# A change to a kernel

A Trainium2 kernel in raw Bass. Each change is traced through the code before it is run; then its result is given, and at the end why.

## The inputs

From the reference program:

~~~python
D_MODEL = 2048
BATCH = 1
SEQ = 256
DEPTH = 2
D_MIX = D_MODEL
D_POOL = D_MIX // 2
POOL_WINDOWS = (2, 4, 8, 16)
N_POOL_GROUPS = len(POOL_WINDOWS)
POOL_C = D_POOL // N_POOL_GROUPS
N_HEADS = 8
NOPE_DIM = 128
ROPE_DIM = 64
V_DIM = 128
D_ATT = N_HEADS * V_DIM
Q_LORA = D_MODEL // 4
KV_LORA = D_MODEL // 4
ROPE_THETA = 10000.0
Q_BLOCK = 128
D_IN = D_POOL + Q_LORA + KV_LORA + ROPE_DIM
D_FF = 5632
CONV_W = 3
PLE_DIM = 256
EPS = 1e-6
kernel_name = 'hybrid_pool_mla_convffn_ple'
_drawn_inputs = setup_inputs
def setup_inputs(seed: int = 0) -> dict:
    key = jax.random.key(seed)
    ks = jax.random.split(key, 24)
    f32 = jnp.float32
    def nrm(k, shape, fan_in):
        return jax.random.normal(k, shape, f32) * (fan_in ** -0.5)
    def gain(k, shape):
        return 1.0 + 0.02 * jax.random.normal(k, shape, f32)
    return {
        'x': jax.random.normal(ks[0], (BATCH, SEQ, D_MODEL), f32),
        'p': jax.random.normal(ks[1], (DEPTH, BATCH, SEQ, PLE_DIM), f32),
        'positions': jnp.broadcast_to(jnp.arange(SEQ, dtype=jnp.int32), (BATCH, SEQ)),
        'norm_mix_g': gain(ks[2], (DEPTH, D_MODEL)),
        'w_in': nrm(ks[3], (DEPTH, D_MODEL, D_IN), D_MODEL),
        'pool_w': nrm(ks[4], (DEPTH, N_POOL_GROUPS, POOL_C, POOL_C), POOL_C),
        'pool_scale': gain(ks[5], (DEPTH, D_POOL)),
        'q_norm_g': gain(ks[6], (DEPTH, Q_LORA)),
        'w_uq': nrm(ks[7], (DEPTH, Q_LORA, N_HEADS * (NOPE_DIM + ROPE_DIM)), Q_LORA),
        'kv_norm_g': gain(ks[8], (DEPTH, KV_LORA)),
        'w_ukv': nrm(ks[9], (DEPTH, KV_LORA, N_HEADS * (NOPE_DIM + V_DIM)), KV_LORA),
        'w_out': nrm(ks[10], (DEPTH, D_MIX, D_MODEL), D_MIX),
        'norm_ffn_g': gain(ks[11], (DEPTH, D_MODEL)),
        'w_up': nrm(ks[12], (DEPTH, D_MODEL, 2 * D_FF), D_MODEL),
        'conv_w': nrm(ks[13], (DEPTH, CONV_W, D_FF), CONV_W),
        'conv_b': 0.01 * jax.random.normal(ks[14], (DEPTH, D_FF), f32),
        'w_down': nrm(ks[15], (DEPTH, D_FF, D_MODEL), D_FF),
        'norm_ple_g': gain(ks[16], (DEPTH, D_MODEL)),
        'w_ple': nrm(ks[17], (DEPTH, PLE_DIM, D_MODEL), PLE_DIM),
        'w_ple_gate': nrm(ks[18], (DEPTH, D_MODEL, D_MODEL), D_MODEL),
        'final_norm_g': gain(ks[19], (D_MODEL,)),
    }
def setup_inputs(seed=0):
    import zlib
    import numpy as np
    out = dict(_drawn_inputs(seed))
    spreads = {}
    factors = {'norm_mix_g': 3.844,
     'pool_scale': 3.944,
     'q_norm_g': 8.0,
     'kv_norm_g': 8.0,
     'norm_ffn_g': 3.499,
     'conv_b': 8.0,
     'norm_ple_g': 8.0,
     'final_norm_g': 2.917}
    for name, (base, spread) in spreads.items():
        noise = np.random.default_rng([zlib.crc32(name.encode()), seed]).standard_normal(out[name].shape)
        drawn = base * np.exp(spread * noise) if base else spread * noise
        out[name] = __import__('jax').numpy.asarray(drawn.astype(out[name].dtype))
    for name, factor in factors.items():
        out[name] = (out[name] * factor).astype(out[name].dtype)
    return out
~~~

## The kernel

This version passes the check below. Parts that the changes do not touch are left out, as marked.

~~~python
from contextlib import ExitStack
import numpy as np
import concourse.bass as bass
from concourse import mybir
P = 128
F32 = mybir.dt.float32
F32R = mybir.dt.float32r
I32 = mybir.dt.int32
ACT = mybir.ActivationFunctionType
ALU = mybir.AluOpType
POOL_WINDOWS = (2, 4, 8, 16)
HEADS, NOPE, ROPE, VDIM = 8, 128, 64, 128
THETA = 10000.0
EPS = 1e-6
# ... lines 15 to 21 stand in the diff
DVE_REDUCED = 18
BLK = 512
T_BANKS = 4
def layer_plan(d_model, d_ff):
    n_blk = d_model // BLK
    units = d_ff // BLK
    kt = d_model // P
    per_block = kt // 4
    c, chunk = 0, {}
    for name, n in (("cq", per_block), ("ckv", per_block), ("kr", 1), ("pool", 2 * per_block), ("uq", 3),
                    ("ukv", 4), ("poolw", 2), ("out", n_blk * per_block), ("ffn", units * 3 * per_block),
# ... lines 33 to 36 left out
    for name, n in (("cq", 1), ("ckv", 1), ("kr", 1), ("pool", 2), ("qrope", 1), ("qnope", 2), ("knope", 2),
                    ("v", 2), ("poolw", 2), ("out", n_blk), ("ffn", units * (2 + n_blk)), ("ple", 2 * n_blk)):
# ... lines 39 to 54 left out
    for i in range(2):
        last[block["poolw"] + i] = 2 * (chunk["poolw"] + i)
# ... lines 57 to 76 left out
def build(nc, x, p, positions, norm_mix_g, w_in, pool_w, pool_scale, q_norm_g, w_uq, kv_norm_g, w_ukv,
          w_out, norm_ffn_g, w_up, conv_w, conv_b, w_down, norm_ple_g, w_ple, w_ple_gate, final_norm_g, out):
    L, D, _ = w_in.shape
    S = x.shape[1]
# ... lines 81 to 84 left out
    TT = S // P
    plan = layer_plan(D, D_FF)
    N_BLK, UNITS, KT = plan["n_blk"], plan["units"], plan["kt"]
    CH, BL, JB = plan["chunk"], plan["block"], plan["job"]
    CHUNKS, BLOCKS, JOBS = plan["chunks"], plan["blocks"], plan["jobs"]
    LKT = LORA // P
# ... lines 91 to 93 left out
    assert CHUNKS % RAW_SLOTS == 0 and 2 * CHUNKS % HALF_SLOTS == 0 and 12 % RAW_SLOTS == 0
# ... lines 95 to 97 left out
    G_MIX, G_FFN, G_PLE = 0, KT, 2 * KT
    POOL_S = 3 * KT
# ... lines 100 to 103 left out
    G_KV = G_Q + LKT
    N_PRM = G_KV + LKT
    ROWS_G = 3 * KT + PKT
    with ExitStack() as ctx:
        def sb(name, shape, dt=F32, scope=ctx):
            return scope.enter_context(nc.sbuf_tensor(name, shape, dt))
        def sem(name):
            return ctx.enter_context(nc.semaphore(name))
        raw = sb("raw", [P, RAW_SLOTS, CHUNK])
        w_hi = sb("w_hi", [P, HALF_SLOTS, HALF], F32R)
        w_lo = sb("w_lo", [P, HALF_SLOTS, HALF], F32R)
        xa = (sb("xa_hi", [P, KT, S], F32R), sb("xa_lo", [P, KT, S], F32R))
        xb = (sb("xb_hi", [P, KT, S], F32R), sb("xb_lo", [P, KT, S], F32R))
        h = sb("h", [P, TT, D])
        ident = sb("ident", [P, P])
        mask = sb("mask", [P, 2 * P])
        band_hi = sb("band_hi", [P, len(POOL_WINDOWS), 3 * P], F32R)
        band_lo = sb("band_lo", [P, len(POOL_WINDOWS), 16], F32R)
# ... lines 122 to 128 stand in the diff
        rstd = {n: sb(f"rstd_{n}", [P, TT]) for n in ("mix", "q", "kv", "ffn", "ple", "final")}
        part = sb("part", [P, TT, 2])
        mean = sb("mean", [P, TT])
        consts = sb("consts", [P, 5, TT])
        C_D, C_LORA, C_EPS, C_POWER, C_HALF = range(5)
        mx = sb("mx", [P, 2, TT])
        nmx = sb("nmx", [P, 2, TT])
        psums = sb("psums", [P, 2, TT])
        prec = sb("prec", [P, 2, TT])
        with ExitStack() as scope:
            rows_g = sb("rows_g", [ROWS_G, L, P], scope=scope)
            rows_c = [sb(f"rows_c{i}", [2 * FKT, L, P], scope=scope) for i in range(2)]
# ... lines 141 to 145 left out
            ang = sb("ang", [P, TT, ROPE // 2], scope=scope)
            turns = sb("turns", [P, 2, TT, ROPE // 2], scope=scope)
            red = sb("red", [P, 2, TT, ROPE // 2], scope=scope)
            table_word = sb("table_word", [P, 1], scope=scope)
            sq_x = sb("sq_x", [P, TT, N_BLK - 1, BLK], scope=scope)
        with ExitStack() as scope:
            with ExitStack() as early:
                lat = sb("lat", [P, 2, TT, BLK], scope=early)
                kr_tok = sb("kr_tok", [P, TT, P], scope=early)
# ... lines 155 to 169 stand in the diff
            gate_tok = sb("gate_tok", [P, TT, BLK], scope=scope)
            up_tok = sb("up_tok", [P, TT, BLK], scope=scope)
            conv = sb("conv", [P, 4, S], scope=scope)
            sig = sb("sig", [P, 4, S], scope=scope)
# ... lines 174 to 180 stand in the diff
        with ExitStack() as scope:
            fin_g = sb("fin_g", [P, D], scope=scope)
        acc = [ctx.enter_context(nc.psum_tensor(f"acc{i}", [P, 2, BLK], F32)) for i in range(2)]
        tps = ctx.enter_context(nc.psum_tensor("tps", [P, T_BANKS, BLK], F32))
        raw_landed = [sem(f"raw_landed{i}") for i in range(RAW_SLOTS)]
        slot_seen = sem("slot_seen")
        scores_seen = sem("scores_seen")
        hi_done = sem("hi_done")
        lo_done = sem("lo_done")
        w_used = sem("w_used")
# ... lines 191 to 206 left out
        prm_ready = sem("prm_ready")
# ... lines 208 to 219 left out
        upool_hi = sem("upool_hi")
# ... lines 221 to 238 left out
        g_hi = sem("g_hi")
        g_lo = sem("g_lo")
# ... lines 241 to 246 left out
        HJ = KT // 2
        def half_of(m):
            return m % HALF_SLOTS
        def block_ready(eng, l, b, v=None):
            base = l * (2 * CHUNKS) if v is None else l * (2 * CHUNKS) + v * 24
            eng.wait_ge(w_used, base + (HALF_SLOTS + LAST[b] + 1))
        def scalar_of(col):
            return prm[:, col:col + 1]
        block = ctx.enter_context(nc.Block())
        @block.sync
        def _(sp):
            def load(l, c, pieces):
                slot = c % RAW_SLOTS
                sp.wait_ge(lo_done, 2 * CHUNKS * l + 2 * c + 2)
                sp.sem_inc(slot_seen, 1)
                src, width, shape = pieces
                dst = raw[:, slot, 0:width]
                if shape is not None:
                    dst = dst.rearrange("p (a b) -> p a b", b=shape)
                sp.dma_start(dst, src).then_inc(raw_landed[slot], 16)
            def rows(w, l, k0, nk, cols, n):
                view = w.rearrange("l (k p) n -> l p k n", p=P)
                return view[bass.ds(l, 1), :, bass.ds(k0, nk), bass.ds(cols, n)].rearrange("l p k n -> p (l k) n")
            def square(w, l, k4, col):
                return rows(w, l, 4 * k4, 4, col, BLK), CHUNK, BLK
            def heads_cols(w, l, width, k0, nk, c0, n):
                view = w.rearrange("l (p k) (h c) -> l p (k h) c", k=LKT, c=width)
                return view[bass.ds(l, 1), :, HEADS * k0:HEADS * (k0 + nk), c0:c0 + n].rearrange(
                    "l p k n -> p (l k) n")
            for i, g in enumerate((norm_mix_g, norm_ffn_g, norm_ple_g)):
                sp.dma_start(rows_g[KT * i:KT * (i + 1)], g.rearrange("l (k p) -> k l p", p=P)).then_inc(
# ... lines 278 to 280 left out
            with sp.Fori(0, L) as l:
                c = CH["cq"]
                for col in (D_POOL, D_POOL + LORA):
                    for k in range(KT // 4):
                        load(l, c, square(w_in, l, k, col))
                        c += 1
                load(l, c, (rows(w_in, l, 0, KT, D_POOL + 2 * LORA, ROPE), KT * ROPE, ROPE))
                c += 1
                for col in (0, BLK):
                    for k in range(KT // 4):
# ... lines 291 to 300 left out
                for i in range(2):
                    src = pool_w[bass.ds(l, 1), 2 * i:2 * i + 2].rearrange("l g (k p) n -> p (l g k) n", p=P)
# ... lines 303 to 308 left out
                def gate_up(l, u, c):
                    for col in (0, D_FF):
                        for k in range(KT // 4):
# ... lines 312 to 314 left out
                def load_at(l, c, u12, pieces):
                    slot = c % RAW_SLOTS
                    sp.wait_ge(lo_done, 2 * CHUNKS * l + 2 * u12 + 2 * c + 2)
                    sp.sem_inc(slot_seen, 1)
# ... lines 319 to 322 left out
                with sp.Fori(1, UNITS) as u:
                    u12 = (u - 1) * 12
                    n = c
                    for col in (0, D_FF):
                        for k in range(KT // 4):
# ... lines 328 to 332 left out
                c += 12 * (UNITS - 1)
                for j in range(N_BLK):
                    load(l, c, (rows(w_down, l, 4 * (UNITS - 1), 4, j * BLK, BLK), CHUNK, BLK))
                    c += 1
                for i in range(2):
                    load(l, c, (rows(w_ple, l, 0, 2, i * 2 * BLK, 2 * BLK), CHUNK, 2 * BLK))
                    c += 1
                    for j in (2 * i, 2 * i + 1):
                        for k in range(KT // 4):
                            load(l, c, square(w_ple_gate, l, k, j * BLK))
                            c += 1
                assert c == CHUNKS
            for c in range(AHEAD // 2):
                sp.wait_ge(lo_done, 2 * CHUNKS * L + 2 * c + 2)
                sp.sem_inc(raw_landed[c % RAW_SLOTS], 16)
# ... lines 348 to 353 left out
        def _(pool):
            n = [0]
            def step(ins):
                n[0] += 1
                ins.then_inc(pool_setup, 1)
            def after():
                pool.wait_ge(pool_setup, n[0])
            step(pool.memset(ident[:, :], 0.0))
            step(pool.memset(mask[:, :], 0.0))
            for i, value in enumerate((1.0 / D, 1.0 / LORA, EPS, -0.5, 0.5)):
                step(pool.memset(consts[:, i, :], value))
            step(pool.iota(inv_cnt[:, :], [[1, 16]], base=1, channel_multiplier=0,
                           allow_small_or_imprecise_dtypes=True))
            after()
            step(pool.affine_select(out=ident[:, :], in_=ident[:, :], compare_op=ALU.not_equal, fill=1.0,
                                    base=0, pattern=[[-1, P]], channel_multiplier=1))
            step(pool.affine_select(out=mask[:, P:2 * P], in_=mask[:, P:2 * P], compare_op=ALU.is_ge,
                                    fill=MASKED, base=0, pattern=[[-1, P]], channel_multiplier=1))
# ... lines 372 to 376 left out
            for i in range(ROPE // 2):
                f = np.float32(1.0) / np.power(np.float32(THETA), np.float32(2 * i) / np.float32(ROPE))
                step(pool.memset(inv_freq[:, i:i + 1], float(f)))
# ... lines 380 to 390 left out
            for g, w in enumerate(POOL_WINDOWS):
                step(pool.memset(band[:, g, :], 1.0 / w))
            after()
            pool.wait_ge(dve_setup, 1)
            for g, w in enumerate(POOL_WINDOWS):
                step(pool.tensor_copy(band[:, g, 0:w], inv_cnt[:, 0:w]))
            after()
            for g, w in enumerate(POOL_WINDOWS):
                for c0, cn in ((0, 2 * P), (2 * P, P)):
                    b = band[:, g, c0:c0 + cn]
                    step(pool.affine_select(out=b, in_=b, compare_op=ALU.is_ge, fill=0.0, base=0,
                                            pattern=[[1, cn]], channel_multiplier=-1))
                    after()
                    step(pool.affine_select(out=b, in_=b, compare_op=ALU.is_ge, fill=0.0, base=w - 1,
                                            pattern=[[-1, cn]], channel_multiplier=1))
            after()
            for g in range(len(POOL_WINDOWS)):
                for c0 in (0, 2 * P):
                    step(pool.tensor_tensor(band[:, g, c0:c0 + P], band[:, g, c0:c0 + P], ident[:, :],
                                            ALU.subtract))
            after()
            step(pool.tensor_copy(band_hi[:, :, :], band[:, :, :]))
            after()
            step(pool.tensor_tensor(band_lo[:, :, :], band[:, :, 0:16], band_hi[:, :, 0:16].bitcast(F32),
                                    ALU.subtract))
            assert n[0] == POOL_SETUP
            pool.wait_ge(x_sq, steps)
            def factor(done, src, dst, n_terms, step0, halved=False):
# ... lines 419 to 430 left out
                ins = pool.tensor_tensor(dst[:, :], mean[:, :], consts[:, C_POWER, :], ALU.pow)
                if halved:
                    ins.then_inc(rstd_step, 1)
                    pool.wait_ge(rstd_step, step0 + k + 3)
                    ins = pool.tensor_tensor(dst[:, :], dst[:, :], consts[:, C_HALF, :], ALU.mult)
# ... lines 436 to 438 left out
            pool.sem_inc(rstd_done, 1)
            with pool.Fori(0, L) as l:
                pool.wait_ge(sq_done, TT * (3 * N_BLK * l + 2))
                factor(5 * l + 0, sumsq[:, :, :], rstd["mix"], C_D, STEPS * l)
                pool.wait_ge(sq_lat_done, 2 * TT * l + TT)
                factor(5 * l + 1, sumsq_lat[:, 0, :], rstd["q"], C_LORA, STEPS * l + 4)
                pool.wait_ge(sq_lat_done, 2 * TT * l + 2 * TT)
                factor(5 * l + 2, sumsq_lat[:, 1, :], rstd["kv"], C_LORA, STEPS * l + 6)
                pool.wait_ge(sq_done, TT * (3 * N_BLK * l + N_BLK + 2))
                factor(5 * l + 3, sumsq[:, :, :], rstd["ffn"], C_D, STEPS * l + 8)
# ... lines 449 to 454 stand in the diff
            pool.dma_start(fin_g[:, :], final_norm_g.rearrange("(o n) -> o n", o=1).broadcast_to([P, D])).then_inc(
                fin_landed, 16)
            pool.wait_ge(sq_done, TT * (3 * N_BLK * L + 2))
            factor(5 * L, sumsq[:, :, :], rstd["final"], C_D, STEPS * L)
        @block.scalar
        def _(act):
            copy = nc.scalar.activation
            x_v = x.rearrange("o (t p) n -> p (o t) n", p=P)
            def load_x(j):
# ... lines 464 to 469 left out
            for c0, g in ((G_Q, q_norm_g), (G_KV, kv_norm_g)):
                act.dma_start(prm_all[:, 0:L, c0:c0 + LKT], g.rearrange("l (p k) -> p l k", k=LKT)).then_inc(
# ... lines 472 to 474 left out
            def split(l, m):
                c = m // 2
                act.wait_ge(raw_landed[c % RAW_SLOTS], l * (CHUNKS // RAW_SLOTS * 16) + (c // RAW_SLOTS * 16 + 16))
                act.wait_ge(w_used, l * (2 * CHUNKS) + m + 1)
                copy(w_hi[:, half_of(m), :], raw[:, c % RAW_SLOTS, (m % 2) * HALF:(m % 2 + 1) * HALF],
# ... lines 480 to 483 left out
            act.sem_inc(sq_done, TT)
# ... lines 485 to 496 left out
            def squares(l, j, number):
                act.wait_ge(h_ready, 3 * N_BLK * l + N_BLK + number)
                for t in range(TT):
                    act.wait_ge(sq_done, TT * (3 * N_BLK * l + number) + t + 1)
                    copy(sq_h[:, t, :], h[:, t, j * BLK:(j + 1) * BLK], ACT.Square,
# ... lines 502 to 504 left out
            with act.Fori(0, L) as l:
                act.wait_ge(prm_ready, l + 1)
                mix_job = lambda i: gained(l, JB["mix"] + i, xa, 2 * i, G_MIX + 2 * i, hT_hi)
# ... lines 508 to 553 left out
                def pooled(i):
                    b = BL["pool"] + i
                    block_ready(act, l, b)
                    for t in range(TT):
                        copy(up_[0][:, t, :], acc[b % 2][:, t, :], ACT.Copy,
                             scale=rstd["mix"][:, t:t + 1]).then_inc(upool_hi, 1)
# ... lines 560 to 572 left out
                def qk(b, kt, number=None):
                    if number is None:
# ... lines 575 to 577 left out
                    for k in range(2):
                        whole(l, b, k, xa[0][:, kt + 2 * k:kt + 2 * k + 2, :].rearrange("p a b -> p (a b)"), qk_hi)
# ... lines 580 to 602 left out
                def pool_rows(n):
                    b = BL["poolw"] + n
# ... lines 605 to 635 left out
                def out_job(j):
                    for i in (2 * j, 2 * j + 1):
                        norm_job(JB["ffn_norm"], i, xa, G_FFN)
# ... lines 639 to 650 left out
                def split_u(l, v, m):
                    c = m // 2
                    act.wait_ge(raw_landed[c % RAW_SLOTS],
                                l * (CHUNKS // RAW_SLOTS * 16) + v * (12 // RAW_SLOTS * 16)
                                + (c // RAW_SLOTS * 16 + 16))
                    act.wait_ge(w_used, l * (2 * CHUNKS) + v * 24 + (m + 1))
                    copy(w_hi[:, half_of(m), :], raw[:, c % RAW_SLOTS, (m % 2) * HALF:(m % 2 + 1) * HALF],
                         ACT.Copy).then_inc(hi_done, 1)
                def unit(l, u, v, with_down):
                    m0 = 2 * CH["ffn"] + (16 if with_down else 0)
# ... lines 661 to 671 left out
                    if with_down:
                        go(0, 2)
                        at_block(-1)
                        act.wait_ge(g_done, UNITS * l + u)
                        copy(gt[0][:, :, :], conv[:, :, :], ACT.Copy).then_inc(g_hi, 1)
# ... lines 677 to 681 left out
                    act.wait_ge(conv_done, UNITS * l + u + 1)
                    copy(sig[:, :, :], conv[:, :, :], ACT.Tanh, scale=0.5).then_inc(tanh_done, 1)
# ... lines 684 to 688 left out
                with act.Fori(1, UNITS) as u:
                    unit(l, u, u - 1, True)
                act.wait_ge(g_done, UNITS * l + UNITS)
                copy(xa[0][:, 0:4, :], conv[:, :, :], ACT.Copy).then_inc(g_hi, 1)
                d0 = 2 * (CHUNKS - plan["n_blk"] * 4 - 2 - N_BLK)
# ... lines 694 to 742 left out
                steps(l, e0 + 32, e0 + 34)
                gate_tanh(3)
            squares(L, N_BLK - 1, 0)
        @block.vector
        def _(dve):
            n = [0]
            def step(ins):
                n[0] += 1
                ins.then_inc(dve_setup, 1)
# ... lines 752 to 758 stand in the diff
            step(dve.reciprocal(inv_cnt[:, :], inv_cnt[:, :]))
            for i in range(2):
                step(dve.memset(krt[i][ROPE:P, 0, :].bitcast(F32), 0.0))
                step(dve.memset(krt[i][0:ROPE, 1, :].bitcast(F32), 0.0))
            dve.wait_ge(pos_landed, 16)
            step(dve.tensor_copy(pos_f[:, :], pos_i[:, :]))
            after()
            dve.wait_ge(pool_setup, 10 + ROPE // 2)
            for t in range(TT):
                step(dve.tensor_scalar(ang[:, t, :], inv_freq[:, :], pos_f[:, t:t + 1], None, ALU.mult))
            after()
            for i in range(2):
                step(dve.tensor_scalar(turns[:, i], ang[:, :, :], float(1.0 / (2.0 * np.pi)), 0.25 * i, ALU.mult,
# ... lines 772 to 774 left out
            step(dve.tensor_scalar(turns[:, :], turns[:, :], magic, None, ALU.add))
            after()
            step(dve.tensor_scalar(turns[:, :], turns[:, :], magic, None, ALU.subtract))
            after()
            parts = [6.28125]
            parts.append(float(np.float32(np.float64(2 * np.pi - parts[0]) // 2.0 ** -20 * 2.0 ** -20)))
            parts.append(float(np.float32(2 * np.pi - parts[0] - parts[1])))
            for i in range(2):
                step(dve.scalar_tensor_tensor(red[:, i], turns[:, i], -parts[0], ang[:, :, :], ALU.mult, ALU.add))
            after()
            for c in parts[1:]:
                step(dve.scalar_tensor_tensor(red[:, :], turns[:, :], -c, red[:, :], ALU.mult, ALU.add))
                after()
            step(dve.tensor_scalar(red[:, 1], red[:, 1], float(np.pi / 2), None, ALU.add))
# ... lines 789 to 802 stand in the diff
                    base = l * (2 * CHUNKS)
                else:
                    base = l * (2 * CHUNKS) + v * 24
                dve.wait_ge(hi_done, base + (m + 1))
                dve.wait_ge(w_used, base + (m + 1))
                dve.tensor_tensor(w_lo[:, half_of(m), :], raw[:, c % RAW_SLOTS, (m % 2) * HALF:(m % 2 + 1) * HALF],
                                  w_hi[:, half_of(m), :].bitcast(F32), ALU.subtract).then_inc(lo_done, 1)
            def steps(l, a, b):
                for m in range(a, b):
                    split(l, m + AHEAD)
            split(0, 0)
            split(0, 1)
            def lo(dst, src, hi, gain=None):
                if gain is None:
                    return dve.tensor_tensor(dst, src, hi.bitcast(F32), ALU.subtract)
                return dve.scalar_tensor_tensor(dst, src, gain, hi.bitcast(F32), ALU.mult, ALU.subtract)
            def gained(l, job, dst, kt, gain, hi_sem, value):
                dve.wait_ge(hi_sem, value)
                for i in range(2):
                    ins = lo(dst[1][:, kt + i, :], tps[:, job % T_BANKS, i * S:(i + 1) * S], dst[0][:, kt + i, :],
                             scalar_of(gain + i))
                ins.then_inc(t_done, 1)
            with dve.Fori(0, L) as l:
                dve.wait_ge(prm_ready, l + 1)
                mix_job = lambda i: gained(l, JB["mix"] + i, xa, 2 * i, G_MIX + 2 * i, hT_hi, 3 * HJ * l + i + 1)
# ... lines 828 to 857 left out
                dve.tensor_tensor(o1, o1, kr_tmp[:, 0], ALU.subtract)
# ... lines 859 to 864 left out
                lo(krt[1][0:ROPE, 0, :], bank[0:ROPE], krt[0][0:ROPE, 0, :])
                lo(krt[1][ROPE:P, 1, :], bank[ROPE:P], krt[0][ROPE:P, 1, :]).then_inc(t_done, 1)
# ... lines 867 to 869 left out
                def pooled(i):
                    b = BL["pool"] + i
                    for t in range(TT):
                        dve.wait_ge(upool_hi, 2 * TT * l + TT * i + t + 1)
                        lo(up_[1][:, t, :], acc[b % 2][:, t, :], up_[0][:, t, :],
                           rstd["mix"][:, t:t + 1]).then_inc(acc_free[b % 2], 1)
                def diffs(i):
                    for k in range(2):
# ... lines 878 to 881 left out
                        lo(two(xb[1]), tps[:, job % T_BANKS, :], two(xb[0])).then_inc(t_done, 1)
# ... lines 883 to 890 left out
                for t in range(TT):
                    q = acc[b % 2][:, t, :].rearrange("p (h c) -> p h c", c=ROPE)
                    o = qr_tok[:, t, :].rearrange("p (h c) -> p h c", c=ROPE)
                    tmp = [qr_tmp[:, i, :].rearrange("p (h c) -> p h c", c=half) for i in range(2)]
# ... lines 895 to 902 left out
                    dve.tensor_tensor(o1, o1, tmp[0], ALU.subtract).then_inc(qr_step, 1)
# ... lines 904 to 907 left out
                def qk(b, kt, number):
                    for k in range(2):
                        dve.wait_ge(qk_hi, 8 * l + number + k + 1)
                        two = lambda x: x[:, kt + 2 * k:kt + 2 * k + 2, :].rearrange("p a b -> p (a b)")
                        lo(two(xa[1]), acc[b % 2][:, k, :], two(xa[0])).then_inc(acc_free[b % 2], 1)
# ... lines 913 to 920 left out
                for i in range(2):
# ... lines 922 to 924 left out
                    lo(two(qrt[1]), tps[:, job % T_BANKS, :], two(qrt[0])).then_inc(t_done, 1)
                steps(l, 44, 46)
                for i in range(2):
                    b = BL["v"] + i
                    for t in range(TT):
                        dve.wait_ge(v_hi, 4 * l + 2 * i + t + 1)
                        lo(v[1][:, t, i * BLK:(i + 1) * BLK], acc[b % 2][:, t, :],
                           v[0][:, t, i * BLK:(i + 1) * BLK]).then_inc(acc_free[b % 2], 1)
                steps(l, 46, 48)
                def pool_rows(n):
                    b = BL["poolw"] + n
                    for i in range(4):
# ... lines 937 to 939 left out
                        ins = lo(xb[1][:, kt, :], acc[b % 2][:, i // 2, (i % 2) * S:(i % 2 + 1) * S],
# ... lines 941 to 943 left out
                for i in range(HEADS + 2):
                    k = i % 2
                    if i < HEADS:
                        bank = tps[:, JS[i] % T_BANKS]
                        dve.wait_ge(t_ready, JOBS * l + JS[i] + 1)
                        dve.sem_inc(scores_seen, 1)
# ... lines 950 to 959 left out
                    if i >= 2:
                        dve.wait_ge(y_hi, HEADS * l + i - 1)
                        lo(xb[1][:, PKT + i - 2, :], tps[:, JY[i - 2] % T_BANKS, 0:S],
                           xb[0][:, PKT + i - 2, :]).then_inc(t_done, 1)
                    if 1 <= i <= HEADS:
                        dve.wait_ge(pt_hi, HEADS * l + i)
                        lo(pt[1][:, :], tps[:, JT[i - 1] % T_BANKS, 0:3 * P], pt[0][:, :]).then_inc(t_done, 1)
# ... lines 967 to 980 left out
                def add_block(l, b, j, v, finished):
# ... lines 982 to 985 left out
                    if finished:
                        dve.wait_ge(acc_free[b % 2], BLOCKS * l + 2 * (b // 2 + 2))
                        dve.sem_inc(h_ready, 1)
                def out_job(j):
                    for i in (2 * j, 2 * j + 1):
                        gained(l, JB["ffn_norm"] + i, xa, 2 * i, G_FFN + 2 * i, hT_hi, 3 * HJ * l + HJ + i + 1)
# ... lines 992 to 1007 left out
                def unit(l, u, vv, with_down):
                    m0 = 2 * CH["ffn"] + (16 if with_down else 0)
                    b0 = BL["ffn"] + (2 if with_down else 0)
                    j0 = JB["ffn"] + (4 if with_down else 0)
                    c0 = 8 * UNITS * l + 8 * u
# ... lines 1013 to 1017 left out
                    def tap(t, ft):
                        return prm[:, bass.ds(4 * u + (TAP[t] + ft), 1)]
                    def gate_t(ft):
                        return tps[:, (j0 + ft // 2) % T_BANKS, (ft % 2) * S:(ft % 2 + 1) * S]
                    if with_down:
                        go(0, 2)
                        dve.wait_ge(g_hi, UNITS * l + u)
                        lo(gt[1][:, :, :], conv[:, :, :], gt[0][:, :, :]).then_inc(g_lo, 1)
                    go(2, 11)
                    for ft in range(4):
                        if ft % 2 == 0:
                            job_ready(ft // 2)
                        dve.tensor_scalar(conv[:, ft, :], gate_t(ft), tap(2, ft),
                                          prm[:, bass.ds(4 * u + (BIAS + ft), 1)], ALU.mult,
                                          ALU.add).then_inc(conv_step, 1)
                    for ft in range(4):
                        dve.wait_ge(conv_step, c0 + (ft + 1))
                        dve.scalar_tensor_tensor(conv[:, ft, 1:S], gate_t(ft)[:, 0:S - 1], tap(1, ft), conv[:, ft, 1:S],
                                                 ALU.mult, ALU.add).then_inc(conv_step, 1)
                    for ft in range(4):
                        dve.wait_ge(conv_step, c0 + (4 + ft + 1))
                        ins = dve.scalar_tensor_tensor(conv[:, ft, 2:S], gate_t(ft)[:, 0:S - 2], tap(0, ft),
                                                       conv[:, ft, 2:S], ALU.mult, ALU.add)
# ... lines 1041 to 1043 left out
                    dve.sem_inc(conv_done, 1)
                    go(11, 14)
                    dve.wait_ge(tanh_done, UNITS * l + u + 1)
                    dve.scalar_tensor_tensor(conv[:, :, :], sig[:, :, :], 1.0, conv[:, :, :], ALU.add,
                                             ALU.mult).then_inc(silu_done, 1)
                    go(14, 16)
                    def gated():
                        dve.wait_ge(silu_done, UNITS * l + u + 1)
                        for k in range(2):
                            job_ready(2 + k)
                            two = conv[:, 2 * k:2 * k + 2, :].rearrange("p a b -> p (a b)")
# ... lines 1055 to 1057 left out
                        dve.sem_inc(g_done, 1)
                    if with_down:
                        go(16, 19)
                        add_block(l, b0 + 2, 0, vv, False)
                        gated()
                        go(19, 21)
                        add_block(l, b0 + 3, 1, vv, False)
                        go(21, 23)
                        add_block(l, b0 + 4, 2, vv, False)
                        go(23, 24)
                        add_block(l, b0 + 5, 3, vv, False)
                    else:
                        gated()
# ... lines 1071 to 1078 stand in the diff
                def ple_job(j):
                    for i in (2 * j, 2 * j + 1):
                        gained(l, JB["ple_norm"] + i, xb, 2 * i, G_PLE + 2 * i, hT_hi, 3 * HJ * l + 2 * HJ + i + 1)
                steps(l, d0, d0 + 1)
                dve.wait_ge(p_hi, l + 1)
                two = lambda x: x[:, :, :].rearrange("p a b -> p (a b)")
                lo(two(ppt[1]), tps[:, JB["p"] % T_BANKS, :], two(ppt[0])).then_inc(t_done, 1)
                steps(l, d0 + 1, d0 + 2)
                for j in range(N_BLK):
                    add_block(l, bd + j, j, None, True)
# ... lines 1089 to 1091 left out
                def gate(j):
# ... lines 1093 to 1101 left out
                                                 ALU.mult).then_inc(ple_step, 1)
                    for t in range(TT):
                        hb = h[:, t, j * BLK:(j + 1) * BLK]
                        dve.wait_ge(ple_step, TT * N_BLK * l + TT * j + t + 1)
                        ins = dve.scalar_tensor_tensor(hb, sg[:, j % 2, t, :], 0.5, hb, ALU.mult, ALU.add)
                    ins.then_inc(h_ready, 1)
                steps(l, e0 + 2, e0 + 12)
                gate(0)
                steps(l, e0 + 12, e0 + 20)
                gate(1)
# ... lines 1112 to 1118 stand in the diff
            dve.wait_ge(rstd_done, 5 * L + 2)
            dve.wait_ge(h_ready, 3 * N_BLK * L + N_BLK)
            for j in range(N_BLK):
                for t in range(TT):
                    hb = h[:, t, j * BLK:(j + 1) * BLK]
                    dve.scalar_tensor_tensor(hb, hb, rstd["final"][:, t:t + 1], fin_g[:, j * BLK:(j + 1) * BLK],
                                             ALU.mult, ALU.mult).then_inc(fin_done, 1)
        @block.tensor
        def _(pe):
            pe.sem_inc(w_used, HALF_SLOTS)
            pe.wait_ge(rows_landed, 16 * 4)
            pe.wait_ge(pool_setup, 9)
            for l in range(L):
                pe.transpose(tps[:, l, 0:ROWS_G], rows_g[:, l, :], ident[0:ROWS_G, 0:ROWS_G])
            pe.wait_ge(conv_landed, 16 * 3)
            for l in range(L):
                pe.transpose(tps[:, l, TAP[0]:TAP[2]], rows_c[0][:, l, :], ident[0:2 * FKT, 0:2 * FKT])
                pe.transpose(tps[:, l, TAP[2]:G_Q], rows_c[1][:, l, :], ident[0:2 * FKT, 0:2 * FKT]).then_inc(prm_t, 1)
            def three(dst, a_hi, a_lo, b_hi, b_lo, first, last):
                pe.matmul(dst, a_hi, b_hi, start=first, stop=False)
# ... lines 1139 to 1146 stand in the diff
                if v is None:
                    pe.wait_ge(acc_free[b % 2], BLOCKS * l + 2 * (b // 2 + 1))
                else:
                    pe.wait_ge(acc_free[b % 2], BLOCKS * l + (2 + N_BLK) * v + 2 * (b // 2 + 1))
            def square_half(l, m, b, x, kt, first, last, v=None):
                hi, lo = halves(l, m, v)
                if first:
                    free_acc(l, b, v)
                for k in range(2):
                    cols = slice(k * BLK, (k + 1) * BLK)
                    for t in range(TT):
                        tok = slice(t * P, (t + 1) * P)
                        ins = three(acc[b % 2][:, t, :], x[0][:, kt + k, tok], x[1][:, kt + k, tok], hi[:, cols],
                                    lo[:, cols], first and k == 0, last and k == 1)
                ins.then_inc(w_used, 1)
            def square_halves(l, m, b, x, a, z, v=None):
                for i in range(a, z):
                    square_half(l, m + i, b, x, 2 * i, i == 0, i == KT // 2 - 1, v)
            def new_job(l, job, v=None):
                pe.wait_ge(t_done, JOBS * l + (job + 1) if v is None else JOBS * l + 4 * v + (job + 1))
# ... lines 1167 to 1169 left out
            def block_split(l, b, v=None):
                if v is None:
# ... lines 1172 to 1182 left out
            with pe.Fori(0, L) as l:
# ... lines 1184 to 1189 left out
                for i in range(4):
                    jobs_split(l, JB["mix"] + 2 * i + 1)
                    square_halves(l, m, b, xa, 2 * i, 2 * i + 2)
# ... lines 1193 to 1198 left out
                square_halves(l, m, b, xa, 0, 4)
                def turn_lat(i, job):
                    pe.wait_ge(lat_norm, 2 * l + i + 1)
                    for k in range(2):
                        turn(l, job + k, lambda t, n: lat[:, i, t, :].rearrange("p (f k) -> p f k", k=LKT)[
                            :, :, 2 * k + n])
                turn_lat(0, JB["cq"])
                square_halves(l, m, b, xa, 4, 8)
                m, b = 2 * CH["kr"], BL["kr"]
                hi, lo = halves(l, m)
                free_acc(l, b)
# ... lines 1210 to 1215 stand in the diff
                ins.then_inc(w_used, 2)
                m, b = 2 * CH["pool"], BL["pool"]
                square_halves(l, m, b, xa, 0, 2)
                pe.wait_ge(kr_step, 3 * l + 3)
                bank = new_job(l, JB["kr"])
                for t in range(TT):
                    ins = pe.transpose(bank[:, t * P:(t + 1) * P], kr_tok[:, t, :], ident[:, :])
                ins.then_inc(t_ready, 1)
                turn_lat(1, JB["ckv"])
                square_halves(l, m, b, xa, 2, 8)
                def diffs(i):
# ... lines 1227 to 1229 left out
                    for k in range(2):
# ... lines 1231 to 1233 left out
                        for n in range(2):
                            f = slice((2 * k + n) * P, (2 * k + n + 1) * P)
                            d = bank[:, n * S:(n + 1) * S]
                            pe.matmul(d, up_[0][:, 0, f], band_hi[:, g, 0:S], start=True, stop=False)
                            pe.matmul(d, up_[1][:, 0, f], band_hi[:, g, 0:S], start=False, stop=False)
                            pe.matmul(d[:, 0:16], up_[0][:, 0, f], band_lo[:, g, :], start=False, stop=False)
                            pe.matmul(d[:, P:S], up_[0][:, 1, f], band_hi[:, g, S:S + P], start=False, stop=False)
                            ins = pe.matmul(d[:, P:S], up_[1][:, 1, f], band_hi[:, g, S:S + P], start=False,
# ... lines 1242 to 1244 left out
                square_halves(l, m, b, xa, 0, 2)
                diffs(0)
                square_halves(l, m, b, xa, 2, 8)
                m, b = 2 * CH["uq"], BL["qrope"]
                jobs_split(l, JB["cq"] + 1)
                free_acc(l, b)
                for i in range(2):
                    hi, lo = halves(l, m + i)
                    for k in range(2):
                        cols = slice(k * BLK, (k + 1) * BLK)
                        for t in range(TT):
                            tok = slice(t * P, (t + 1) * P)
                            kt = 2 * i + k
                            ins = three(acc[b % 2][:, t, :], xb[0][:, LAT_Q + kt, tok], xb[1][:, LAT_Q + kt, tok],
                                        hi[:, cols], lo[:, cols], kt == 0, kt == LKT - 1)
                    ins.then_inc(w_used, 1)
                def by_feature(m, b, lat_t):
                    parts = []
                    for n in range(2):
                        free_acc(l, b + n)
                        for i in range(2):
                            for k in range(LKT):
                                if n == 0 and i == 0:
                                    parts.append(halves(l, m + k))
                                hi, lo = parts[k]
                                for bank in range(2):
# ... lines 1271 to 1273 left out
                                    ins = three(dst, hi[:, cols], lo[:, cols], xb[0][:, lat_t + k, :],
# ... lines 1275 to 1286 left out
                for i in range(2):
                    turn(l, JB["qrope"] + i, lambda t, n: qr_tok[:, t, (2 * i + n) * P:(2 * i + n + 1) * P])
                m, b = m + LKT, BL["v"]
                parts = []
                for n in range(2):
                    free_acc(l, b + n)
                    for k in range(LKT):
                        if n == 0:
                            parts.append(halves(l, m + k))
                        hi, lo = parts[k]
                        cols = slice(n * BLK, (n + 1) * BLK)
                        for t in range(TT):
                            tok = slice(t * P, (t + 1) * P)
                            ins = three(acc[(b + n) % 2][:, t, :], xb[0][:, LAT_KV + k, tok],
                                        xb[1][:, LAT_KV + k, tok], hi[:, cols], lo[:, cols], k == 0, k == LKT - 1)
# ... lines 1302 to 1305 left out
                def scores(i):
                    bank = new_job(l, JS[i]) if i > 0 else tps[:, JS[0] % T_BANKS]
                    for t in range(TT):
# ... lines 1309 to 1311 left out
                        three(dst, xa[0][:, Q_T + i, tok], xa[1][:, Q_T + i, tok], xa[0][:, K_T + i, 0:nk],
                              xa[1][:, K_T + i, 0:nk], True, False)
# ... lines 1314 to 1326 left out
                    bank = new_job(l, JT[i])
                    for n in range(3):
                        ins = pe.transpose(bank[:, n * P:(n + 1) * P], prob[:, i % 2, n * P:(n + 1) * P],
                                           ident[:, :])
                    ins.then_inc(t_ready, 1)
                def pool_out(i):
                    b = BL["poolw"] + i
                    hi, lo = halves(l, 2 * (CH["poolw"] + i))
                    free_acc(l, b)
                    for g in range(2):
# ... lines 1337 to 1342 stand in the diff
                                            k == 1)
                    ins.then_inc(w_used, 2)
                jobs_split(l, JB["qrope"] + 1)
                block_split(l, BL["v"])
                m_out, b_out = 2 * CH["out"], BL["out"]
                for i in range(HEADS + 2):
                    if i < HEADS:
                        scores(i)
                    if 2 <= i <= HEADS:
                        outputs(i - 2)
# ... lines 1353 to 1357 left out
                    elif i <= HEADS:
                        j, k = (i - 1) // 4, (i - 1) % 4
                        if j == 0 and k == 2:
                            block_split(l, BL["poolw"] + 1)
# ... lines 1362 to 1386 left out
                def down(m, b, g, v=None):
                    for i in range(2):
                        hi, lo = halves(l, m + i, v)
                        if i == 0:
                            free_acc(l, b, v)
                        for k in range(2):
                            cols = slice(k * BLK, (k + 1) * BLK)
                            for t in range(TT):
                                tok = slice(t * P, (t + 1) * P)
                                ft = 2 * i + k
                                ins = three(acc[b % 2][:, t, :], g[0][:, ft, tok], g[1][:, ft, tok], hi[:, cols],
                                            lo[:, cols], ft == 0, ft == 3)
                        ins.then_inc(w_used, 1)
                        yield i
                def unit(u, v, with_down):
                    m0 = 2 * CH["ffn"] + (16 if with_down else 0)
# ... lines 1403 to 1408 left out
                    if with_down:
                        square_halves(l, m0, b0, xa, 0, 8, v)
                    else:
                        square_halves(l, m0, b0, xa, 0, 2, v)
# ... lines 1413 to 1415 left out
                        square_halves(l, m0, b0, xa, 2, 6, v)
                        jobs_split(l, JB["ffn_norm"] + 7)
                        square_halves(l, m0, b0, xa, 6, 8, v)
                    square_halves(l, m0 + 8, b0 + 1, xa, 0, 3, v)
                    turn_rows(gate_tok, b0, 0)
                    square_halves(l, m0 + 8, b0 + 1, xa, 3, 8, v)
                    if with_down:
                        pe.wait_ge(g_lo, UNITS * l + u)
# ... lines 1424 to 1431 left out
                with pe.Fori(1, UNITS) as u:
                    unit(u, u - 1, True)
                m, b = 2 * (CH["ple"] - N_BLK), BL["ple"] - N_BLK
                pe.wait_ge(g_lo, UNITS * l + UNITS)
                for j in range(N_BLK):
                    for i in down(m + 2 * j, b + j, xa):
# ... lines 1438 to 1444 left out
                m, b = 2 * CH["ple"], BL["ple"]
                jobs_split(l, JB["p"])
                for i in range(2):
                    parts = [halves(l, m), None]
                    for n in range(2):
                        free_acc(l, b + n)
                        cols = slice(n * BLK, (n + 1) * BLK)
                        for k in range(2):
                            if n == 0 and k == 1:
                                parts[1] = halves(l, m + 1)
                            hi, lo = parts[k]
                            for t in range(TT):
                                tok = slice(t * P, (t + 1) * P)
                                ins = three(acc[(b + n) % 2][:, t, :], ppt[0][:, k, tok], ppt[1][:, k, tok],
                                            hi[:, cols], lo[:, cols], k == 0, k == 1)
# ... lines 1460 to 1491 left out
~~~

## The check

Each version is built for the chip and then run in the instruction-level simulator with its race detector on. The run must end, and the outputs must be finite and agree with the reference within bounds. A version can fail by a data race, a semaphore race, a deadlock, NaN or inf, wrong values, a read of memory that it has not written, or a refusal by the build. The simulator fills memory that was never written with NaN and refuses most reads of bytes that still belong to an earlier tile.

## Change 1, to the kernel above

~~~diff
--- before.py
+++ after.py
@@ -15,7 +15,7 @@
 MASKED = -3.0e38
 CHUNK = 2048
 HALF = CHUNK // 2
-RAW_SLOTS = 3
+RAW_SLOTS = 4
 HALF_SLOTS = 6
 AHEAD = 4
 POOL_SETUP = 44 + 4 * len(POOL_WINDOWS) + 4 * len(POOL_WINDOWS)
@@ -122,7 +122,7 @@
         cos = sb("cos", [P, TT, ROPE // 2])
         sin = sb("sin", [P, TT, ROPE // 2])
         prm_all = sb("prm_all", [P, L + 1, N_PRM])
-        prm = sb("prm", [P, N_PRM])
+        prm = prm_all[:, L, :]
         krt = (sb("krt_hi", [P, 2, S], F32R), sb("krt_lo", [P, 2, S], F32R))
         sumsq = sb("sumsq", [P, TT, N_BLK])
         sumsq_lat = sb("sumsq_lat", [P, 2, TT])
@@ -155,15 +155,16 @@
                 kr_in = sb("kr_in", [P, TT, ROPE], scope=early)
                 kr_tmp = sb("kr_tmp", [P, 2, TT, ROPE // 2], scope=early)
                 sq_lat = sb("sq_lat", [P, TT, BLK], scope=early)
+            with ExitStack() as early:
+                qr_tok = sb("qr_tok", [P, TT, BLK], scope=early)
+                qr_tmp = sb("qr_tmp", [P, 2, BLK // 2], scope=early)
             v = (sb("v_hi", [P, TT, HEADS * VDIM], F32R, scope=scope),
                  sb("v_lo", [P, TT, HEADS * VDIM], F32R, scope=scope))
             qrt = (sb("qrt_hi", [P, HEADS // 2, S], F32R, scope=scope),
                    sb("qrt_lo", [P, HEADS // 2, S], F32R, scope=scope))
-            up_ = (sb("upool_hi", [P, TT, BLK], F32R, scope=scope),
-                   sb("upool_lo", [P, TT, BLK], F32R, scope=scope))
             with ExitStack() as early:
-                qr_tok = sb("qr_tok", [P, TT, BLK], scope=early)
-                qr_tmp = sb("qr_tmp", [P, 2, BLK // 2], scope=early)
+                up_ = (sb("upool_hi", [P, TT, BLK], F32R, scope=early),
+                       sb("upool_lo", [P, TT, BLK], F32R, scope=early))
             prob = sb("prob", [P, 2, 3 * P], scope=scope)
             pt = (sb("pt_hi", [P, 3 * P], F32R, scope=scope), sb("pt_lo", [P, 3 * P], F32R, scope=scope))
         with ExitStack() as scope:
@@ -174,7 +175,7 @@
             gt = (sb("gt_hi", [P, 4, S], F32R, scope=scope), sb("gt_lo", [P, 4, S], F32R, scope=scope))
             p_tok = sb("p_tok", [P, TT, PLE], scope=scope)
             ppt = (sb("ppt_hi", [P, 2, S], F32R, scope=scope), sb("ppt_lo", [P, 2, S], F32R, scope=scope))
-            sq_h = sb("sq_h", [P, TT, BLK], scope=scope)
+            sq_h = sb("sq_h", [P, TT, BLK], mybir.dt.bfloat16, scope=scope)
         with ExitStack() as scope:
             pw = sb("pw", [P, 2, TT, 2 * BLK], scope=scope)
             sg = sb("sg", [P, 2, TT, BLK], scope=scope)
@@ -449,6 +450,9 @@
                 pool.wait_ge(t_ready, JOBS * l + JB["ffn"] + 1)
                 pool.dma_start(p_tok[:, :, :], p_v[bass.ds(l, 1)].rearrange("l p t n -> p (l t) n")).then_inc(
                     p_landed, 16)
+                pool.wait_ge(g_hi, UNITS * l + UNITS)
+                pool.tensor_tensor(xa[1][:, 0:4, :], conv[:, :, :], xa[0][:, 0:4, :].bitcast(F32),
+                                   ALU.subtract).then_inc(g_lo, 1)
                 pool.wait_ge(sq_done, TT * (3 * N_BLK * l + 2 * N_BLK + 2))
                 factor(5 * l + 4, sumsq[:, :, :], rstd["ple"], C_D, STEPS * l + 12, halved=True)
             pool.wait_ge(h_ready, 3 * N_BLK * L + N_BLK)
@@ -752,7 +756,7 @@
             def after():
                 dve.wait_ge(dve_setup, n[0])
             dve.sem_inc(h_ready, N_BLK)
-            dve.sem_inc(lo_done, HALF_SLOTS)
+            dve.sem_inc(lo_done, 2 * RAW_SLOTS)
             for i in range(2):
                 dve.sem_inc(acc_free[i], 2)
             dve.wait_ge(pool_setup, 8)
@@ -789,14 +793,13 @@
             after()
             step(dve.tensor_scalar(red[:, :], red[:, :], 3.1415925, -3.1415925, ALU.min, ALU.max))
             assert n[0] == DVE_REDUCED
-            step(dve.memset(prm_all[:, L, :], 0.0))
             for l in range(L):
                 dve.wait_ge(prm_t, l + 1)
                 step(dve.tensor_copy(prm_all[:, l, 0:G_Q], tps[:, l, 0:G_Q]))
             after()
             dve.sem_inc(t_done, T_BANKS)
             dve.wait_ge(lat_landed, 16 * 2)
-            dve.tensor_copy(prm[:, :], prm_all[:, 0, :]).then_inc(prm_ready, 1)
+            dve.tensor_copy(prm, prm_all[:, 0, :]).then_inc(prm_ready, 1)
             def split(l, m, v=None):
                 c = m // 2
                 if v is None:
@@ -1071,8 +1074,6 @@
                 unit(l, 0, 0, False)
                 with dve.Fori(1, UNITS) as u:
                     unit(l, u, u - 1, True)
-                dve.wait_ge(g_hi, UNITS * l + UNITS)
-                lo(xa[1][:, 0:4, :], conv[:, :, :], xa[0][:, 0:4, :]).then_inc(g_lo, 1)
                 d0 = 2 * (CHUNKS - 4 * N_BLK - 2 - N_BLK)
                 e0 = d0 + 2 * N_BLK
                 bd = BL["ple"] - N_BLK
@@ -1112,7 +1113,7 @@
                 steps(l, e0 + 20, e0 + 30)
                 gate(2)
                 steps(l, e0 + 30, e0 + 34)
-                dve.tensor_copy(prm[:, :], prm_all[:, bass.ds(l + 1, 1), :].rearrange("p a b -> p (a b)")).then_inc(
+                dve.tensor_copy(prm, prm_all[:, bass.ds(l + 1, 1), :].rearrange("p a b -> p (a b)")).then_inc(
                     prm_ready, 1)
                 gate(3)
             dve.wait_ge(fin_landed, 16)
@@ -1139,8 +1140,8 @@
                 pe.matmul(dst, a_lo, b_hi, start=False, stop=False)
                 return pe.matmul(dst, a_hi, b_lo, start=False, stop=last)
             def halves(l, m, v=None):
-                base = l * (2 * CHUNKS) + (HALF_SLOTS + m + 1) if v is None else \
-                    l * (2 * CHUNKS) + v * 24 + (HALF_SLOTS + m + 1)
+                base = l * (2 * CHUNKS) + (2 * RAW_SLOTS + m + 1) if v is None else \
+                    l * (2 * CHUNKS) + v * 24 + (2 * RAW_SLOTS + m + 1)
                 pe.wait_ge(lo_done, base)
                 return w_hi[:, half_of(m), :], w_lo[:, half_of(m), :]
             def free_acc(l, b, v=None):
@@ -1210,6 +1211,8 @@
                 for t in range(TT):
                     tok = slice(t * P, (t + 1) * P)
                     for k in range(KT):
+                        if (t, k) == (TT - 1, KT - 1):
+                            halves(l, m + 1)
                         cols = slice(k * ROPE, (k + 1) * ROPE)
                         ins = three(acc[b % 2][:, t, 0:ROPE], xa[0][:, k, tok], xa[1][:, k, tok], hi[:, cols],
                                     lo[:, cols], k == 0, k == KT - 1)
@@ -1337,6 +1340,8 @@
                         for n in range(2):
                             dst = acc[b % 2][:, g, n * S:(n + 1) * S]
                             for k in range(2):
+                                if g == n == k == 1:
+                                    halves(l, 2 * (CH["poolw"] + i) + 1)
                                 cols = slice((2 * g + k) * S + n * P, (2 * g + k) * S + (n + 1) * P)
                                 d = DIFF + 4 * i + 2 * g + k
                                 ins = three(dst, hi[:, cols], lo[:, cols], xb[0][:, d, :], xb[1][:, d, :], k == 0,
~~~

### Trace

1. The hunks in order.
 - `RAW_SLOTS` 3 to 4: `raw` grows by 2048*4 = 8192 bytes per partition, and there is one more `raw_landed`.
 - `prm` becomes a view of row L of `prm_all`.
 - `qr_tok`/`qr_tmp` move to the start of the attention scope, over `lat`; `up_` moves under `prob`/`pt`.
 - `sq_h` becomes bf16.
 - GpSimd gains the last `xa[1]` residue and its `g_lo` increment; VectorE loses both, with the wait on `g_hi`.
 - `lo_done` is seeded with 8, and `halves` counts from 8.
 - The memset of `prm_all[:, L, :]` goes; the two `prm` copies are reworded.
 - The kr and poolw matmuls gain a wait for their second half.

2. Slot arithmetic. Chunks per layer: 4+4+1+8+3+4+2+16+132 = 174, and the ple loader adds 2+16 = 18, so 192. 192 % 4 = 0, 384 % 6 = 0 and 12 % 4 = 0, so the assert holds. Per layer each slot gets 48 loads (768 counts), and per unit 3 loads (48 counts), as the ScalarE formulas compute. Crossing a layer, c = 192 and 193 give slots 0 and 1.

3. Loads. `load` waits for 2c+2 in layer 0. The seed 8 admits c = 0..3 (2, 4, 6, 8). c = 4 needs 10, so both halves of chunk 0 have been subtracted. Middle: c = 100 needs 202, so 194 halves are done, through chunk 96, the former owner of slot 0. Last: the tail wait 384L+2 means 384L-6 halves, covering chunk 192L-4. `halves` waits for 8+m+1, exactly half m. `block_ready` counts `w_used`, whose seed is still `HALF_SLOTS`, so it needs no edit.

4. Did three raw slots order anything else? The kr block ends with `ins.then_inc(w_used, 2)` and used to wait only for half 16. ScalarE then may write half 23 into w_hi slot 5 once `w_used` is 24 = 6+18, while VectorE may still be reading half 17 there. Before, chunk 11 could land only after `lo_done` reached 24 = 6+18, which covered half 17. With seed 8 that load needs only 16 halves. The new `halves(l, m + 1)` before the last product makes the +2 follow half 17, which closes the hole.

5. The same wait is added for poolw: m = 48 and 50, second halves 49 and 51. The condition `g == n == k == 1` is met once, before the last `three`, and the increment hangs on that product. The uq, V and ple code printed calls `halves` for each half it releases.

6. Could these waits hang? Half 17 may be split when `w_used` is at least 18, and it is 22 before kr ends. For poolw, `steps(l, 44, 46)` and `steps(l, 46, 48)` split halves 48 to 51 before VectorE reaches `pool_rows`. For kr the VectorE steps around the block are left out; nothing printed has VectorE waiting for kr before split 17.

7. Unused second halves: kr loads 16*64 = 1024 words, so its second half is old data. Chunk 8 is now in slot 0, filled in full by chunks 0 and 4. poolw chunks 24 and 25 use slots 0 and 1, also filled. No unwritten bytes.

8. Space, in bytes. raw 32768, w 49152, xa 32768, xb 32768, h 16384: 163840. ident 512, mask 1024, bands 6400, cos/sin 512, `prm_all` 3*240*4 = 2880, krt 4096: 179264. The small tensors are 224, or about 512 if each is padded to 32: at most 179776. The attention scope peaks at v 16384 + qrt 8192 + up_ 8192 = 32768. The FFN scope is 4*4096 + gt 8192 + p_tok 2048 + ppt 4096 + sq_h 2048 = 32768. The total is at most 212544, against 224-16 = about 208 KiB, the usable size that the Trainium skill's SBUF page gives. It fits, narrowly.

9. Overlay of `qr_tok` (0-4096) and `qr_tmp` (to 6144) on `lat`. The last `lat` readers are the TensorE transposes in `turn_lat(1, ...)`, issued before the pool and qrope matmuls. The skill's TensorE page states that matmuls complete in program order, so a finished qrope block implies those reads ended. `v_hi` then covers `qr_tok`: the qrope turns precede every V matmul, and ScalarE's V copies need V in `acc`.

10. Overlay of `prob` (24576-27648) and `pt` (to 30720) on `up_`. `prob` depends on scores, and TensorE reads `up_` in `diffs`, whose products `pool_out` uses. The call of `diffs(1)` is in left-out lines; VectorE's diffs section stands before its qrope section, and TensorE waits `jobs_split(l, JB["qrope"] + 1)` before `scores(0)`. Then `p_tok` and `ppt` cover `prob`/`pt`: the p DMA waits for the first ffn job, behind all attention on TensorE. `sq_h` (30720-32768) covers only the tail of `up_lo`, a subset of its old range; the next layer's `up_lo` write waits for `upool_hi`, which ScalarE raises after its squares.

11. bf16 `sq_h`. It is an elementwise SBUF result of an activation. The sum that matters is `sumsq`, still fp32, and the skill's activation-table page says the accumulator adds fp32 results. The accumulator argument is in a left-out line; even rounded squares would shift a 2048-term mean by roughly 1e-4 or less.

12. `prm` as a view. `prm_all[:, 0, :]` is written to column 232 from PSUM and beyond by the two gain DMAs, waited by `lat_landed`; the first copy then fills all 240 columns, so the memset had no reader left. At l = 0 of 2, row 1 is copied to row 2. At l = 1 row 2 is copied onto itself: exact overlap, values unchanged, written long before. The removed memset carried one `dve_setup` step, but it stood after the `DVE_REDUCED` assert, and `after()` uses `n[0]`.

13. The GpSimd residue. `g_hi` gets ten increments in units 1..10 and the eleventh after the `xa[0]` copy; the wait 11l+11 is that copy. That copy followed `g_done` 11l+11, so `conv` is final and the up and gate matmuls on `xa` are finished. Operands are all SBUF, the output F32R like `band_lo`, and each core stays in its partitions.

14. Does `g_lo` with two incrementers race? VectorE's tenth increment precedes its conv chain and `g_done`, hence GpSimd's. Next layer's first VectorE increment follows `down`, which waits for 11l+11. Overwrites of `conv` by `pw`, or of `xa[1]` by mix, also follow those TensorE products. GpSimd's next wait, the ple squares, comes later in the chain, so no cycle arises.

15. Weighing. The riskiest access is ScalarE's write of w_hi slot 5 for half 23 against VectorE's read of half 17, closed by the added `halves(l, m + 1)`. The residual risks are the left-out kr steps and about 300 bytes of space. No fault was found, so a pass is forecast.

Verdict before the run: it passes the check (chance of passing: 86 in 100).

### Result

The version passed the check.

## Why change 1 passed

A near version failed with a data race:

~~~text
RaceCondition: Single-core race (core 0)
WRITE(w_hi) without proper synchronization with prior op READ(w_hi) which is DVE instruction #61, but this WRITE is only synchronized with DVE instructions through #60.
Prior Instruction I-2805 : DVE TensorTensor wait:S[w_used]>=R[DVE_tmp_2801] out=[dt.float32r@w_lo_set+5120:[[6144, 128], [1, 1024]]] in=[dt.float32@raw_set+1024:[[8192, 128], [1, 1024]], dt.float32@w_hi_set+5120:[[6144, 128], [1, 1024]]] op=AluOpType.subtract  update:S[lo_done]++1
[cut]
~~~

From that version to this one:

~~~diff
--- before.py
+++ after.py
@@ -1212,4 +1212,6 @@
                     tok = slice(t * P, (t + 1) * P)
                     for k in range(KT):
+                        if (t, k) == (TT - 1, KT - 1):
+                            halves(l, m + 1)
                         cols = slice(k * ROPE, (k + 1) * ROPE)
                         ins = three(acc[b % 2][:, t, 0:ROPE], xa[0][:, k, tok], xa[1][:, k, tok], hi[:, cols],
@@ -1339,4 +1341,6 @@
                             dst = acc[b % 2][:, g, n * S:(n + 1) * S]
                             for k in range(2):
+                                if g == n == k == 1:
+                                    halves(l, 2 * (CH["poolw"] + i) + 1)
                                 cols = slice((2 * g + k) * S + n * P, (2 * g + k) * S + (n + 1) * P)
                                 d = DIFF + 4 * i + 2 * g + k
~~~

The easiest place to break is the kr block. Its last product carries `ins.then_inc(w_used, 2)`, which releases halves 16 and 17, though the block reads only half 16. ScalarE may write half 23 into `w_hi` slot 5 (23 % 6) once `w_used` is 24 = 6 + 18.

With three raw slots, chunk 11 could load only after `lo_done` reached 24 = 6 + 18, so VectorE had finished half 17. With four slots the seed is 8, and 24 means only 16 halves. The line `halves(l, m + 1)` before the last product makes TensorE wait for half 17 before it raises `w_used`.

The near version lacks it, and the simulator reports a `w_hi` write against a VectorE read at `w_hi_set+5120` (slot 5) and `raw_set+1024` (slot 0, second half). Half 17 fits both: 17 % 6 = 5, and chunk 8 % 4 = 0. The pair is likely halves 17 and 23, since the message does not name them. `pool_out` gets the same wait, for halves 49 and 51, by `halves(l, 2 * (CH["poolw"] + i) + 1)`.

The deciding rule comes from the code and the message: an increment that releases a slot must follow every read of it, unless another wait keeps the next write of the slot behind that read.

On a chip. No chip run of this version is shown, and a pass in the simulator leaves that open.

The trace in hindsight. The forecast was right. Step 4 decided it: it derived, before the run, that the unused half 17 lost its protection and which added line restores it; the near version's message bears out slot 5. One detail of step 9 is false: `turn_lat(1, ...)` is not issued before all the pool matmuls, since `square_halves(l, m, b, xa, 0, 2)` of the first pool block stands ahead of it. It does precede the rest of the pool matmuls and every qrope matmul, so the step's conclusion holds. The pass settles the space doubt of step 8 (about 300 bytes spare by its upper bound) in the build, and in the simulator the order doubts of steps 9, 10 and 14. Step 10 rested on the left-out call of `diffs(1)`, step 6 on left-out kr steps, and step 11 on a left-out accumulator argument and an estimated error.

To carry over. When a ring is deepened, check each release that counts a slot the releasing engine does not read: the shallower ring's load wait may have been all that kept a later write behind another engine's read of that slot.
